# Conditioned trunk: attention, gated feed-forward, state-space mixer and routed experts

A Trainium2 kernel in raw Bass, and a series of changes to it. Each change is traced through the code, then its result is given.

The sync queue streams weight pieces through a ring of 14 slots, and the tensor queue takes them in the same order, announcing each by `piece_done`. Modulation rows are products of the conditioning vector; the vector queue turns them into the columns of `modc`, counted by `mod_taken` for groups taken straight from PSUM and by `late_turned` for groups computed in side segments of the feed-forward part. Each of the five norms runs in a circle of queues: squares on the scalar engine, `sums` on the tensor engine, the root on the scalar engine, `inv_rms` and the scaling on the vector engine, and, where a shift applies, `shift` back on the scalar engine. The expert part gathers tokens into blocks, runs seven rounds over the experts with block counts read at run time, and scatters the result into PSUM banks 4 to 7 for `residual(3, ...)`. All order between queues comes from semaphores.

## The inputs

The reference program's inputs, by name, type and shape:

~~~text
x: float32 [1, 256, 1024]
c: float32 [1, 1024]
positions: int32 [1, 256]
mod_w: float32 [2, 1024, 6144]
mod_b: float32 [2, 6144]
norm_mix_g: float32 [2, 1024]
norm_ffn_g: float32 [2, 1024]
ev_w_in: float32 [1, 1024, 3072]
ev_conv_w: float32 [1, 3, 512]
ev_w_out: float32 [1, 1024, 1024]
ffn_w_gate: float32 [1, 1024, 2816]
ffn_w_up: float32 [1, 1024, 2816]
ffn_w_down: float32 [1, 2816, 1024]
ssm_a_re: float32 [1, 64, 64]
ssm_a_im: float32 [1, 64, 64]
ssm_log_step: float32 [1, 64]
ssm_b_re: float32 [1, 64, 64, 16]
ssm_b_im: float32 [1, 64, 64, 16]
ssm_c_re: float32 [1, 64, 16, 64]
ssm_c_im: float32 [1, 64, 16, 64]
ssm_d: float32 [1, 1024]
glu_w: float32 [1, 1024, 2048]
glu_b: float32 [1, 2048]
moe_router_w: float32 [1, 1024, 8]
moe_router_b: float32 [1, 8]
moe_w_gate: float32 [1, 8, 1024, 3584]
moe_w_up: float32 [1, 8, 1024, 3584]
moe_w_down: float32 [1, 8, 3584, 1024]
final_norm_g: float32 [1024]
~~~

## The kernel

This version passes the check below. Parts that the changes do not touch are left out, as marked.

~~~python
from contextlib import ExitStack
import numpy as np
import concourse.bass as bass
from concourse import mybir
ALU = mybir.AluOpType
ACT = mybir.ActivationFunctionType
AX = mybir.AxisListType
F32 = mybir.dt.float32
I32 = mybir.dt.int32
P = 128
D = 1024
T = 256
NC = D // P
EPS = 1e-6
HEADS, HEAD = 8, 64
D_FF = 2816
D_FFE = 3584
EXPERTS = 8
FB = 256
FF_UNITS = D_FF // FB
ROUND = 512
ROUNDS = D_FFE // ROUND
BLK = 32
LEAST = 2
SLOT = 128
UPTO = [min(8 * (e + 1), 14 + 2 * e) if e else 8 for e in range(EXPERTS)]
MOST = UPTO[-1]
GATHERS = MOST * BLK // SLOT
GATHERED = [-(-n * BLK // SLOT) for n in UPTO]
GATHER_AT = [range(GATHERED[e - 1] if e else 0, GATHERED[e]) for e in range(EXPERTS)]
GU, DN = 2, 1
STEP = GU + DN
PAIRS = ROUNDS * EXPERTS * STEP
assert T <= 8 * BLK and MOST == 2 * T // BLK + LEAST * (EXPERTS - 2)
GROUPS, GCH, STATES = 64, 16, 64
LB = P // GCH
KB = T // LB
TILES = GROUPS * STATES // P
BATCHES = 4
BT = TILES // BATCHES
RING = 14
PIECE = 2048
W_IN, W_OUT, SSM, GLU = 12, 4, 3 * BATCHES, 8
MORE, MORE_AT = 2, EXPERTS * STEP
MOD_GROUPS = 24
GAP_MODS, ROUTER_MODS = range(19, 22), range(22, MOD_GROUPS)
DENSE = 2 * GAP_MODS.stop + W_IN + W_OUT + 3 * FF_UNITS
PRE = DENSE + SSM + GLU + 2 * len(ROUTER_MODS)
C_ID, C_ROT, C_ONE, C_TRI, C_BIAS, C_IOTA, C_REV, C_INV = 0, 240, 368, 496, 624, 1008, 1136, 1152
C_EPS, C_QUAD = 1153, 1154
C_THR, C_E1, C_E32, C_SID = 1155, 1161, 1169, 1185
C_SEL = 1213
C_ALL = 1341
K_C, K_MODB, K_GAIN, K_CONV, K_D, K_GLUB, K_ARE, K_AIM, K_LS, K_RB, K_RW = 0, 8, 104, 144, 156, 164, 180, 212, 244, 276, 292
K_ALL = 356
MAGIC = 12582912.0
PI_LOW = 3.1415925
def two_pi_parts():
    full = 2 * np.pi
    first = 6.28125
    second = float(np.float32(np.round((full - first) * 2 ** 20) / 2 ** 20))
    return first, second, float(np.float32(full - first - second))
def side_plan():
    uses = {("param", 0): 2, ("param", 1): 2, ("param", 2): 1, ("param", 3): 2, ("param", 4): 2}
    at = {}
    for q in range(BATCHES):
        for s in range(5):
            at.setdefault(5 + 7 * q + s, []).append(("param", q, s))
    segments = [n for n in range(3 * FF_UNITS + 1) if n != 2]
    free = [n for n in segments if n not in at and n < 3 * FF_UNITS]
    for g, n in zip(range(MOD_GROUPS // 2, GAP_MODS.start), free):
        at.setdefault(n, []).append(("rows", g, 0))
    plan, use = {}, 0
    for n in segments:
        for kind, i, s in at.get(n, []):
            plan.setdefault(n, []).append((kind, i, s, use))
            use += uses.get((kind, s), 1)
    return plan
PLAN = side_plan()
USE = {(kind, i, s): use for steps in PLAN.values() for kind, i, s, use in steps}
LATE_AT = {n: i for n, steps in PLAN.items() for kind, i, _, _ in steps if kind == "rows"}
assert list(LATE_AT.values()) == list(range(MOD_GROUPS // 2, GAP_MODS.start))
SIDE_USES = sum(2 if kind == "param" and i != 2 else 1 for steps in PLAN.values() for kind, _, i, _ in steps)
ROW_USES = [use for (kind, _, _), use in USE.items() if kind == "rows"]
def psum_count(use):
    return use + 1 - sum(u < use for u in ROW_USES)
def stream_order():
    def mod(a, b):
        return [("mod", i) for i in range(2 * a, 2 * b)]
    order = mod(0, 4) + [("in", w) for w in range(W_IN)] + mod(4, 10) + [("out", w) for w in range(W_OUT)] + mod(10, 12)
    def side(n):
        return [p for kind, g, _, _ in PLAN.get(n, []) if kind == "rows" for p in mod(g, g + 1)]
    for f in range(FF_UNITS):
        order += [("gate", f)] + side(3 * f) + [("up", f)] + side(3 * f + 1)
        if f:
            order += [("down", f - 1)] + side(3 * f + 2)
    return order + [("down", FF_UNITS - 1)] + mod(GAP_MODS.start, GAP_MODS.stop)
def pair_plan():
    plan, last, queue = [], {}, list(range(RING // 2))
    for n in range(PAIRS):
        if n < RING // 2:
            s = n
        elif MORE_AT <= n < MORE_AT + MORE:
            s = RING // 2 + n - MORE_AT
            queue.append(s)
        else:
            s = queue.pop(0)
            queue.append(s)
        plan.append((s, last.get(s)))
        last[s] = n
    return plan
PAIR_PLAN = pair_plan()
ORDER = stream_order()
AT = {key: n for n, key in enumerate(ORDER)}
assert len(ORDER) == DENSE
def trunk_kernel(nc, xt_in, pos_in, cols_in, consts_in, ssm_in, dense_in, expert_in, ssm_scr, out):
    ctx = ExitStack()
    with ctx:
        def sb(name, cols, dt=F32):
            return ctx.enter_context(nc.sbuf_tensor(name, [P, cols], dt))
        def sem(name):
            return ctx.enter_context(nc.semaphore(name))
        PS = ctx.enter_context(nc.psum_tensor("PS", [P, 8, 512], F32))
# ... lines 124 to 140 left out
        def chunked(b):
            return b.rearrange("p (c t) -> p c t", c=NC)
        A, B, H = chunked(buf_a), chunked(buf_b[:, :]), chunked(buf_h)
        def resid(k):
            return A if k < 2 else B
        def scratch(k):
            return B if k < 2 else A
# ... lines 148 to 154 left out
        def swap16(rows, a, b):
            at = C_SEL + 32 * (2 * a + b)
            return consts[rows, at:at + 32]
        o = 0
        def take(n):
            nonlocal o
            o += n
            assert o <= 10240
            return work[:, o - n:o]
# ... lines 164 to 187 left out
        def take(n):
            nonlocal o
            o += n
            assert o <= 1612
            return extra[:, o - n:o]
# ... lines 193 to 200 left out
        def gain(k):
            return cols[:, K_GAIN + 8 * k:K_GAIN + 8 * k + 8]
        def part(k, which):
            at = 48 * (k // 2) + 24 * (k % 2) + 8 * which
            return modc[:, at:at + 8]
# ... lines 206 to 208 left out
        def row_late(n):
            at = NC * 32 + P * (1 + n % 4)
            return ssm_par[:, at:at + P]
# ... lines 212 to 237 left out
        def slot(n):
            return ring[:, (n % RING) * PIECE:(n % RING + 1) * PIECE]
        def expert_at(rnd, e):
            return (rnd * EXPERTS + e) * STEP
        def pair_slot(n):
            s = PAIR_PLAN[n][0]
            if s < RING // 2:
                return ring[:, 2 * s * PIECE:(2 * s + 2) * PIECE]
            s -= RING // 2
            return more[:, 2 * s * PIECE:(2 * s + 2) * PIECE]
        def pair_sem(n):
            s = PAIR_PLAN[n][0]
            return ring_full[2 * s] if s < RING // 2 else (more_full0, more_full1)[s - RING // 2]
        def pair_full(n):
            s = PAIR_PLAN[n][0]
            dense_uses = sum(m % RING == 2 * s for m in range(PRE)) if s < RING // 2 else 0
            return pair_sem(n), 16 * (dense_uses + sum(PAIR_PLAN[m][0] == s for m in range(n + 1)))
        def mod_cell(g):
            return PS[:, 6 + g // 4 % 2, g % 4 * P:(g % 4 + 1) * P]
        def gap_cell(n):
            return PS[:, 3, n * P:(n + 1) * P]
        def blocks_upto(eng):
            return [eng.value_load(items[0:1, e:e + 1], min_val=LEAST * (e + 1), max_val=UPTO[e]) for e in range(EXPERTS)]
        block = ctx.enter_context(nc.Block())
        @block.sync
        def _(sp):
            def load(n, src):
                if n >= RING:
                    sp.wait_ge(piece_done, n - RING + 1)
                sp.dma_start(slot(n), src).then_inc(ring_full[n % RING], 16)
            for n in range(DENSE):
                load(n, dense_in[n])
            sp.wait_ge(bt_spilled, 16 * BATCHES)
            sp.wait_ge(ct_spilled, 16 * BATCHES)
            sp.wait_ge(t_spilled, 16 * BATCHES)
            for n in range(SSM):
                load(DENSE + n, ssm_scr[n])
            for n in range(GLU):
                load(DENSE + SSM + n, dense_in[DENSE + n])
            for n in range(2 * len(ROUTER_MODS)):
                load(DENSE + SSM + GLU + n, dense_in[DENSE + GLU + n])
            def load_pair(n):
                sp.dma_start(pair_slot(n), expert_in[n]).then_inc(pair_sem(n), 16)
            for n in range(RING // 2):
                sp.wait_ge(piece_done, 1 + max(m for m in range(PRE) if m % RING in (2 * n, 2 * n + 1)))
                load_pair(n)
            sp.wait_ge(items_ready, 1)
            upto = blocks_upto(sp)
            for n in range(RING // 2, PAIRS):
                prior = PAIR_PLAN[n][1]
                if prior is None:
                    sp.wait_ge(e_gather, GATHERS)
                    sp.wait_ge(spread_psum, 1)
                else:
                    step, k = divmod(prior, STEP)
                    rnd, e = divmod(step, EXPERTS)
                    sp.wait_ge(gu_done if k < GU else down_done, upto[e] + upto[-1] * rnd)
                load_pair(n)
        AT_BT, AT_T, AT_CT = DENSE, DENSE + BATCHES, DENSE + 2 * BATCHES
        AT_GLU = DENSE + SSM
        @block.tensor
        def _(pe):
            used = [0]
            def piece():
                n = used[0]
                pe.wait_ge(ring_full[n % RING], 16 * (n // RING + 1))
                used[0] += 1
                return slot(n)
            def k_chunks(w):
                return w.rearrange("p (c n) -> p c n", c=NC)
            def sums(k, bank):
                for cp in range(4):
                    pe.wait_ge(squares_ready, 4 * k + cp + 1)
                    for c in (2 * cp, 2 * cp + 1):
                        mm = pe.matmul(PS[:, bank, 0:T], ones, scratch(k)[:, c, :], start=(c == 0), stop=(c == NC - 1))
                mm.then_inc(sumsq_ready, 1)
            def mod_rows(g, to, cond=cond32):
                for h in range(2):
                    w = piece().rearrange("p (c q n) -> p c q n", c=4, q=4)
                    for c in range(4):
                        for q in range(4):
                            mm = pe.matmul(to[32 * q:32 * q + 32], cond[:, 32 * (4 * h + c):32 * (4 * h + c) + 32], w[:, c, q, :],
                                           start=(h == 0 and c == 0), stop=(h == 1 and c == 3), skip_group_check=True)
                    mm.then_inc(piece_done, 1)
            def spin(n, bank):
                for _ in range(n):
                    pe.matmul(PS[:, bank, 0:T], ident, consts[:, 0:T], start=True, stop=True)
            def dense(bank, moving, chunk_sem=None, chunk_base=0, chunks=1):
                w = k_chunks(piece())
                for j in range(2):
                    for c in range(NC):
                        if chunk_sem is not None and j == 0:
                            pe.wait_ge(chunk_sem, chunk_base + c // chunks + 1)
                        mm = pe.matmul(PS[:, bank, j * T:(j + 1) * T], w[:, c, j * P:(j + 1) * P], moving[:, c, :],
                                       start=(c == 0), stop=(c == NC - 1))
                mm.then_inc(piece_done, 1)
            pe.wait_ge(tables_loaded, 16)
            pe.wait_ge(cond_ready, 1)
# ... lines 336 to 339 left out
            def rope(s):
                pe.wait_ge(proj_act, s + 1)
                if s >= 2:
                    pe.wait_ge(rope_ready, s - 1)
                src = (qT, kT)[s // 2]
                pe.matmul(PS[:, 3 + s % 2, :], rot, src[:, (s % 2) * 512:(s % 2 + 1) * 512], start=True,
                          stop=True).then_inc(rope_psum, 1)
            for w in range(W_IN):
                if w >= 2:
# ... lines 349 to 353 left out
                if w in (4, 5):
                    wv = k_chunks(piece())
                    for tt in range(2):
                        for c in range(NC):
                            mm = pe.matmul(PS[:, bank, tt * T:(tt + 1) * T], H[:, c, tt * P:(tt + 1) * P], wv[:, c, :],
                                           start=(c == 0), stop=(c == NC - 1))
                    mm.then_inc(piece_done, 1)
                elif w == 0:
                    dense(bank, H, h_ready, 0)
# ... lines 363 to 366 left out
            def score(h):
# ... lines 368 to 373 left out
                pe.matmul(PS[:, bank, 128:384], qT[r0:r0 + 64, ch + 128:ch + 256], kT[r0:r0 + 64, ch:ch + 256],
                          start=True, stop=True).then_inc(scores_ready, 1)
            def turn(h):
                pe.wait_ge(probs_ready, h + 1)
# ... lines 378 to 417 left out
            def side_bank(u):
                if u >= 2:
                    pe.wait_ge(param_evac, u - 1)
                return 2 + u % 2
            def param_step(q, s, use):
# ... lines 423 to 442 left out
                if s in (3, 4):
                    pe.wait_ge(param_evac, USE["param", q, 2] + 1)
                    for half in range(2):
                        bank = side_bank(use + half)
# ... lines 447 to 452 left out
            def segment(n):
                for kind, i, s, use in PLAN.get(n, []):
                    if kind == "param":
                        param_step(i, s, use)
                    else:
                        mod_rows(i, PS[:, side_bank(use), 0:P], cond_late)
            def down(f):
                pe.wait_ge(hid_ready, f + 1)
                if f == 0:
                    pe.wait_ge(mod_taken, 3)
                w = piece()
                for j in range(2):
                    for n in range(NC):
                        mm = pe.matmul(PS[:, 4 + n // 2, (n % 2) * T:(n % 2 + 1) * T],
                                       w[:, j * D + n * P:j * D + (n + 1) * P],
                                       f_hid[:, (f % 2) * 512 + j * T:(f % 2) * 512 + (j + 1) * T],
                                       start=(f == 0 and j == 0 and n % 2 == 0), stop=(f == FF_UNITS - 1 and j == 1),
                                       skip_group_check=True)
                mm.then_inc(piece_done, 1)
            for f in range(FF_UNITS):
                if f:
# ... lines 474 to 483 left out
                if f:
                    down(f - 1)
                    segment(3 * f + 2)
            down(FF_UNITS - 1)
            segment(3 * FF_UNITS)
            sums(2, 0)
            pe.wait_ge(param_evac, SIDE_USES)
            for g in GAP_MODS:
                mod_rows(g, gap_cell(g - GAP_MODS.start), cond_late)
            pe.wait_ge(h_ready, 3 * NC)
            for gp in range(2):
                for bp in range(2):
                    for i in range(4):
                        rows = slice(32 * i, 32 * i + 32)
                        for j in range(4):
# ... lines 499 to 502 left out
                                           start=(bp == 0), stop=(bp == 1), skip_group_check=True)
                        if gp == 1 and bp == 1:
                            mm.then_inc(u_turned, 1)
            for q in range(BATCHES):
                w = piece().rearrange("p (t r m) -> p t r m", t=BT, r=2)
                pe.wait_ge(u_ready, 4)
                if q == 1:
                    pe.wait_ge(mod_taken, 4)
                if q >= 2:
                    pe.wait_ge(v_ready, 4 * (q - 1))
                for tl in range(BT):
                    s, i, more = 4 * q + tl // 2, 2 * (tl % 2), 1 + (tl < BT - 2)
                    for ri in range(2):
                        mm = pe.matmul(PS[:, 2 * (q % 2) + ri, tl * 64:(tl + more) * 64], w[:, tl, ri, :],
                                       U4[:, i:i + 2, s:s + more].rearrange("p i s k -> p s i k"), start=True, stop=True)
                mm.then_inc(piece_done, 1)
            def own(q, slot_, i):
                return PS[32 * i:32 * i + 32, 4 + q, slot_ * P:(slot_ + 1) * P]
            for q in range(BATCHES):
                w = piece().rearrange("p (g m) -> p g m", g=16)
                for s in range(4):
                    for i in range(4):
                        mm = pe.matmul(own(q, s, i), U4[:, i, 4 * q + s], w[:, 4 * s + i, :], start=(s == 0), stop=False,
                                       skip_group_check=True)
                mm.then_inc(piece_done, 1)
            for q in range(BATCHES):
                w = piece().rearrange("p (t r m) -> p t r m", t=BT, r=2)
                pe.wait_ge(xs_ready, 2 * (q + 1))
                for s in range(4):
                    for ri in range(2):
                        for i in range(4):
                            tl, rows = 2 * s + i // 2, slice(64 * (i % 2), 64 * (i % 2) + 64)
                            mm = pe.matmul(own(q, s, i), xs[rows, ri, BT * q + tl], w[rows, tl, ri, :], start=False,
                                           stop=(ri == 1), skip_group_check=True)
                mm.then_inc(piece_done, 1)
            for i in range(4):
                if i >= 2:
                    pe.wait_ge(x_updated, 16 + 2 * (i - 1))
                if i == 0:
                    dense(4, gT, gelu_ready, 0, 2)
                else:
                    dense(4 + i % 2, gT)
                dense(6 + i % 2, gT)
            sums(3, 0)
            for g in ROUTER_MODS:
                mod_rows(g, gap_cell(g - ROUTER_MODS.start), cond_late)
            for c in range(NC):
                pe.wait_ge(h_ready, 3 * NC + c + 1)
                for tt in range(2):
                    mm = pe.matmul(PS[:, 5, tt * 8:tt * 8 + 8], H[:, c, tt * P:(tt + 1) * P],
                                   cols[:, K_RW + 8 * c:K_RW + 8 * c + 8], start=(c == 0 and tt == 0), stop=(c == NC - 1),
                                   skip_group_check=True)
# ... lines 555 to 562 left out
            M = r[5]
# ... lines 564 to 566 left out
            pe.matmul(PS[:, 2, 16:24], ones, M[:, 0:8], start=True, stop=False)
            pe.matmul(PS[:, 2, 16:24], ones, M[:, 8:16], start=False, stop=True).then_inc(pos_ready, 1)
            def gather(g):
                pe.wait_ge(sel_ready, g + 1)
                if g >= 2:
                    pe.wait_ge(hg_ready, g - 1)
                bank = 6 - 2 * (g % 2)
                for c in range(NC):
                    for tt in range(2):
                        mm = pe.matmul(PS[:, bank + c // 4, (c % 4) * SLOT:(c % 4 + 1) * SLOT],
                                       h_tm[:, tt * D + c * P:tt * D + (c + 1) * P],
                                       sel[:, tt * MOST * BLK + g * SLOT:tt * MOST * BLK + (g + 1) * SLOT], start=(tt == 0), stop=(tt == 1))
                mm.then_inc(e_gather, 1)
            def spread_turn():
                pe.wait_ge(spread_ready, 1)
                pe.wait_ge(hg_ready, 4)
                for k in range(8):
                    mm = pe.transpose(PS[:, 4 + k // 4, (k % 4) * P:(k % 4 + 1) * P], spread[:, k * P:(k + 1) * P], ident)
                mm.then_inc(spread_psum, 1)
# ... lines 586 to 594 left out
            def e_down(at):
                for ch in range(4):
                    w = pair_slot(at + GU)[:, ch * D:(ch + 1) * D]
                    for q in range(4):
                        mm = pe.matmul(PS[32 * q:32 * q + 32, 1, 0:256], hidT[:, ch * BLK:(ch + 1) * BLK],
                                       w[:, q * 256:(q + 1) * 256], start=(ch == 0), stop=(ch == 3))
                mm.then_inc(down_done, 1)
            def scatter(first=False, last=False):
                for h in range(2):
                    for q in range(4):
                        rows = slice(BLK * q, BLK * q + BLK)
                        mm = pe.matmul(PS[:, 4 + q, h * T:(h + 1) * T], accb[rows, h * P:(h + 1) * P], gtb[rows, :],
                                       start=(first and h == 0), stop=last, skip_group_check=True)
                mm.then_inc(e_scat, 1)
            spin(9, 3)
            pe.wait_ge(htm_ready, 4)
            gather(0)
            gather(1)
            pe.wait_ge(items_ready, 1)
            upto = blocks_upto(pe)
            for rnd in range(ROUNDS):
# ... lines 616 to 653 left out
            e_down(expert_at(ROUNDS - 1, EXPERTS - 1))
            pe.wait_ge(gt_ready, upto[-1])
            scatter()
            pe.wait_ge(gt_ready, upto[-1] + 1)
            pe.wait_ge(acc_done, upto[-1] * ROUNDS + 1)
            scatter(last=True)
            spin(9, 2)
            sums(4, 0)
        @block.scalar
        def _(act):
            steps = [0]
            def copy(out_ap, in_ap):
                return act.activation(out_ap, in_ap, ACT.Copy)
            act.dma_start(cols[:, :], cols_in).then_inc(cols_loaded, 16)
            act.dma_start(consts[:, :], consts_in).then_inc(tables_loaded, 16)
            act.dma_start(buf_a, xt_in).then_inc(x_loaded, 16)
            act.wait_ge(cols_loaded, 16)
            act.activation(att_st[:, 0:8], cols[:, K_C:K_C + 8], ACT.Exp, scale=-1.0).then_inc(cond_exp, 1)
            act.activation(s_cols[0], cols[:, K_LS:K_LS + 32], ACT.Exp).then_inc(dt_ready, 1)
            def squares(k, wait):
                for cp in range(4):
                    wait(cp)
                    act.activation(scratch(k)[:, 2 * cp:2 * cp + 2, :], resid(k)[:, 2 * cp:2 * cp + 2, :],
                                   ACT.Square).then_inc(squares_ready, 1)
            def root(k, bank):
                act.wait_ge(sumsq_ready, k + 1)
                act.activation(stat[:, :], PS[:, bank, 0:T], ACT.Sqrt, scale=1.0 / D,
                               bias=consts[:, C_EPS:C_EPS + 1]).then_inc(rms_ready, 1)
            def shift(k, chunks=range(NC)):
                for c in chunks:
                    act.wait_ge(norm_ready, NC * k + c + 1)
                    act.activation(H[:, c, :], scratch(k)[:, c, :], ACT.Identity, bias=part(k, 0)[:, c:c + 1]).then_inc(h_ready, 1)
            def x_wait(k):
                return lambda cp: act.wait_ge(x_updated, 8 * (k - 1) + 2 * (cp + 1))
# ... lines 688 to 690 left out
            root(0, 0)
            act.wait_ge(piece_done, AT["mod", 5] + 1)
            act.dma_start(posi, pos_in.partition_broadcast(P).rearrange("p o t -> p (o t)")).then_inc(pos_loaded, 16)
            act.wait_ge(piece_done, AT["mod", 7] + 1)
            act.dma_start(ssm_par[:, :], ssm_in).then_inc(ssm_loaded, 16)
            shift(0)
            act.wait_ge(decay_arg, 1)
# ... lines 698 to 701 left out
            for w in (0, 1, 2, 3, 4, 5, 6, 7, 10, 11):
                act.wait_ge(piece_done, AT["in", w] + 1)
                src = PS[:, 1 + w % 2, :]
                if w < 4:
# ... lines 706 to 733 left out
            def param_take(u, out_ap, n, view=None):
                act.wait_ge(param_psum, psum_count(u))
                src = PS[:, 2 + u % 2, 0:n]
                copy(out_ap, src if view is None else view(src)).then_inc(param_evac, 1)
# ... lines 738 to 810 left out
            def take_gathered(g):
                act.wait_ge(e_gather, g + 1)
                bank = 6 - 2 * (g % 2)
                copy(hg[:, g * 1024:(g + 1) * 1024].rearrange("p (j c r) -> p c j r", j=4, c=NC),
                     PS[:, bank:bank + 2, :].rearrange("p b (c j r) -> p (b c) j r", c=4, j=4)).then_inc(hg_ready, 1)
            def silu():
                return act.activation(e_act_b, PS[:, 0, 0:SLOT], ACT.Silu)
# ... lines 818 to 846 left out
        def _(dve):
            steps = [0]
            def link(ins):
                steps[0] += 1
                ins.then_inc(dve_step, 1)
                dve.wait_ge(dve_step, steps[0])
            def tt(o_, a, b, op):
                return dve.tensor_tensor(o_, a, b, op)
# ... lines 855 to 870 left out
            def inv_rms(k):
                dve.wait_ge(rms_ready, k + 1)
                link(dve.reciprocal(stat[:, :], stat[:, :]))
            def gains(k):
                a = acol[:, 8 * k:8 * k + 8]
                link(dve.tensor_scalar(a, part(k, 1), 1.0, None, ALU.add))
                link(tt(a, a, gain(k), ALU.mult))
            def scaled(k):
                for c in range(NC):
                    dve.scalar_tensor_tensor(scratch(k)[:, c, :], resid(k)[:, c, :], acol[:, 8 * k + c:8 * k + c + 1], stat[:, :],
                                             ALU.mult, ALU.mult).then_inc(norm_ready, 1)
            def mod_add(to, n, turned):
                return tt(modc[:, to:to + n], turned[:, 0:32 * n:32], mod_bT[:, to:to + n], ALU.add)
            def mod_take(first, last, turned):
                dve.wait_ge(piece_done, AT["mod", 2 * last + 1] + 1)
                g = first
                while g <= last:
                    upto = min(last, g // 4 * 4 + 3)
                    s = dve.transpose(turned[:, (g - first) * P:(upto + 1 - first) * P],
                                      PS[:, 6 + g // 4 % 2, g % 4 * P:(upto % 4 + 1) * P])
                    g = upto + 1
                link(s)
                mod_add(4 * first, 4 * (last + 1 - first), turned).then_inc(mod_taken, 1)
            def gap_take(groups, pieces, turned):
                dve.wait_ge(piece_done, pieces)
                link(dve.transpose(turned, PS[:, 3, 0:len(groups) * P]))
                mod_add(4 * groups.start, 4 * len(groups), turned).then_inc(mod_taken, 1)
            def mod_late(g):
                dve.wait_ge(param_evac, USE["rows", g, 0] + 1)
                if g > MOD_GROUPS // 2:
                    dve.wait_ge(late_turned, 2 * (g - MOD_GROUPS // 2))
                dve.transpose(mod_turned, row_late(g)).then_inc(late_turned, 1)
                dve.wait_ge(late_turned, 2 * (g - MOD_GROUPS // 2) + 1)
                mod_add(4 * g, 4, mod_turned).then_inc(late_turned, 1)
            inv_rms(0)
            mod_take(0, 3, rtmp)
            dve.wait_ge(mod_taken, 1)
            gains(0)
            scaled(0)
# ... lines 910 to 939 left out
            def tmp3(n):
                return sco[:, 0:TILES * n].rearrange("p (t n) -> p t n", n=n)
            def wide(a, n):
                return a.unsqueeze(2).broadcast_to([P, TILES, n])
# ... lines 944 to 947 left out
            for n in (1, 2, 4):
                cmul(fp_re[:, :, n:2 * n], fp_im[:, :, n:2 * n], fp_re[:, :, 0:n], fp_im[:, :, 0:n],
                     wide(fp_re[:, :, n - 1], n), wide(fp_im[:, :, n - 1], n), tmp3(n))
            dve.tensor_copy(cond_late, cond32).then_inc(cond_moved, 1)
            dve.tensor_copy(s_cols[14], aim).then_inc(powers_ready, 1)
            cmul(w_re, w_im, cos_a, sin_a, cos_a, sin_a, t1)
# ... lines 954 to 1004 left out
            def head_pair(j):
                dve.wait_ge(pv_ready, 2 * j + 2)
                dve.tensor_copy(H[:, j, :], PS[:, 1 + j % 2, 0:T]).then_inc(attn_out, 1)
# ... lines 1008 to 1027 left out
            def residual(k, ch, src):
                return dve.scalar_tensor_tensor(resid(k)[:, ch, :], src, part(k, 2)[:, ch:ch + 1], resid(k)[:, ch, :],
                                                ALU.mult, ALU.add)
            mod_take(4, 9, sco)
            dve.wait_ge(mod_taken, 2)
            for w in range(W_OUT):
                dve.wait_ge(piece_done, AT["out", w] + 1)
                for j in range(2):
                    residual(0, 2 * w + j, PS[:, 3 + w % 2, j * T:(j + 1) * T]).then_inc(x_updated, 1)
# ... lines 1037 to 1040 left out
            def block_inputs(q):
                if q == 0:
                    dve.wait_ge(reversed_ready, 1)
                else:
                    dve.wait_ge(param_psum, psum_count(USE["param", q - 1, 2]))
                ts = slice(BT * q, BT * (q + 1))
                def v4(a):
                    return a.rearrange("p (t b c) -> p t b c", t=BT, b=LB)
                o_re, o_im, tmp = v4(bsm[:, 0:1024]), v4(bsm[:, 1024:2048]), v4(buf_b[:, 0:1024])
                pr, pi = [a[:, ts, :].unsqueeze(3).broadcast_to([P, BT, LB, GCH]) for a in (rp_re, rp_im)]
                br, bi = [a[:, ts, :].unsqueeze(2).broadcast_to([P, BT, LB, GCH]) for a in (bb_re, bb_im)]
                tt(o_re, pr, br, ALU.mult)
                link(tt(tmp, pi, bi, ALU.mult))
                link(tt(o_re, o_re, tmp, ALU.subtract))
                tt(o_im, pr, bi, ALU.mult)
                link(tt(tmp, pi, br, ALU.mult))
                tt(o_im, o_im, tmp, ALU.add).then_inc(bsm_ready, 1)
            for f in range(FF_UNITS):
                dve.wait_ge(piece_done, AT["up", f] + 1)
                dve.wait_ge(gate_act, f + 1)
                if f >= 2:
                    dve.wait_ge(piece_done, AT["down", f - 2] + 1)
                tt(f_hid[:, (f % 2) * 512:(f % 2 + 1) * 512], f_act, PS[:, 1, :], ALU.mult).then_inc(hid_ready, 1)
                if f == 0:
                    block_inputs(0)
                for n in LATE_AT:
                    if 3 * (f - 1) < n <= 3 * f:
                        mod_late(LATE_AT[n])
                for q in range(1, BATCHES):
                    if (5 + 7 * (q - 1) + 2) // 3 + 1 == f:
                        block_inputs(q)
            dve.wait_ge(piece_done, AT["down", FF_UNITS - 1] + 1)
            dve.wait_ge(ct_ready, BATCHES)
            dve.wait_ge(bsm_ready, BATCHES)
            for n in range(NC):
                def blocked(a):
                    return a.rearrange("p (k b) -> p b k", b=LB)
                dve.scalar_tensor_tensor(B[:, n, :].rearrange("p (b k) -> p b k", b=LB),
                                         blocked(PS[:, 4 + n // 2, (n % 2) * T:(n % 2 + 1) * T]),
                                         part(1, 2)[:, n:n + 1], blocked(A[:, n, :]), ALU.mult, ALU.add).then_inc(x_updated, 1)
            dve.wait_ge(mod_taken, 3)
            for n in LATE_AT:
                if n > 3 * (FF_UNITS - 1):
                    mod_late(LATE_AT[n])
            dve.wait_ge(late_turned, 2 * len(LATE_AT))
            gains(2)
            inv_rms(2)
            scaled(2)
            gap_take(GAP_MODS, DENSE, ssm_par[:, NC * 32:NC * 32 + len(GAP_MODS) * P])
            dve.wait_ge(mod_taken, 4)
            gains(3)
            for i in range(2, 4):
                dve.wait_ge(u_turned, i + 1)
                dve.tensor_copy(ust[:, i * 512:(i + 1) * 512], PS[:, 4 + i, :]).then_inc(u_ready, 1)
            dtab = pows[:, 0:1024].rearrange("p (t k) -> p t k", k=KB)
            link(dve.tensor_copy(dtab, wide(m8[:, :], KB)))
            link(dve.memset(dtab[:, :, 0:1], 0.0))
# ... lines 1098 to 1101 left out
                def both(a):
                    return a[:, at].unsqueeze(1).broadcast_to([P, 2, 256])
# ... lines 1104 to 1118 left out
            for half in range(2):
                dve.wait_ge(piece_done, AT_CT + 2 * half + 2)
                dve.transpose(
                    y_sb[:, half * 1024:(half + 1) * 1024].rearrange("p (c b k) -> p c b k", c=4, b=LB),
# ... lines 1123 to 1127 left out
            for i in range(4):
                dve.wait_ge(piece_done, AT_GLU + 2 * i + 1)
                dve.wait_ge(sig_ready, i + 1)
                for j in range(2):
                    s = sig[:, (i % 2) * 512 + j * T:(i % 2) * 512 + (j + 1) * T]
                    bias = cols[:, K_GLUB + 2 * i + j:K_GLUB + 2 * i + j + 1]
                    link(dve.scalar_tensor_tensor(s, PS[:, 4 + i % 2, j * T:(j + 1) * T], bias, s, ALU.add, ALU.mult))
                    residual(2, 2 * i + j, s).then_inc(x_updated, 1)
            inv_rms(3)
            scaled(3)
            gap_take(ROUTER_MODS, PRE, reps[:, 0:len(ROUTER_MODS) * P])
            def v2(a):
                return a.rearrange("p (t e) -> p t e", e=EXPERTS)
            def wide2(a):
                return a.unsqueeze(2).broadcast_to([P, 2, EXPERTS])
            logit, eq, first, rest, second, M, place = r
            def best(src, onehot, mx, at):
                link(dve.tensor_reduce(mx, v2(src), AX.X, ALU.max))
                link(tt(v2(eq), v2(src), wide2(mx), ALU.is_equal))
                link(tt(eq, eq, rev, ALU.mult))
                link(dve.tensor_reduce(at, v2(eq), AX.X, ALU.max))
                link(tt(v2(onehot), v2(rev), wide2(at), ALU.is_equal))
# ... lines 1150 to 1166 left out
            link(dve.tensor_tensor_scan(run, ones[:, 0:8], few, 0.0, ALU.mult, ALU.add))
            tt(items[:, 0:EXPERTS], run, consts[:, C_E1:C_E1 + 8], ALU.add).then_inc(items_ready, 1)
            link(tt(ahead, run, few, ALU.subtract))
            dve.wait_ge(picked_ready, 1)
# ... lines 1171 to 1184 left out
                        link(s)
                for t_ in range(2):
                    part_of = sel[:, t_ * MOST * BLK + g * SLOT:t_ * MOST * BLK + (g + 1) * SLOT]
                    at = places[:, g * SLOT:(g + 1) * SLOT]
                    s = dve.scalar_tensor_tensor(part_of, at, slot_of[1][:, t_:t_ + 1], part_of, ALU.is_equal, ALU.add)
                s.then_inc(sel_ready, 1)
            for k, src in enumerate((slot_of[0], slot_of[1], r2[6], r2[7])):
                for t_ in range(2):
                    s = dve.tensor_scalar(spread[:, (2 * k + t_) * P:(2 * k + t_ + 1) * P], ones, src[:, t_:t_ + 1], None, ALU.mult)
            s.then_inc(spread_ready, 1)
            def col(a, at):
                return a[:, bass.ds(at, 1)]
            def wide_block(a, j):
                return a[:, bass.ds(j * 256, 256)]
            def gate_hid():
                return tt(e_hid_b, e_act_b, PS[:, 0, SLOT:2 * SLOT], ALU.mult)
            def turn_hid():
                return dve.transpose(hidT, e_hid_b)
            def keep(dst, rnd):
                if rnd == 0:
                    return dve.tensor_copy(dst, PS[:, 1, 0:256])
                return tt(dst, dst, PS[:, 1, 0:256], ALU.add)
            def gate_rows(j):
                sid = col(consts, j + C_SID)
                dve.scalar_tensor_tensor(gtb, reps[:, 0:256], sid, reps[:, 512:768], ALU.is_equal, ALU.mult)
                dve.scalar_tensor_tensor(gtmp, reps[:, 256:512], sid, reps[:, 768:1024], ALU.is_equal, ALU.mult).then_inc(gate_part, 1)
                dve.wait_ge(gate_part, j + 1)
                tt(gtb, gtb, gtmp, ALU.add).then_inc(gt_ready, 1)
            def keep_last(j):
                tt(accb, wide_block(acc, j), PS[:, 1, 0:256], ALU.add).then_inc(acc_done, 1)
            dve.wait_ge(items_ready, 1)
            blocks = dve.value_load(items[0:1, EXPERTS - 1:EXPERTS], min_val=LEAST * EXPERTS, max_val=MOST)
            for rnd in range(ROUNDS):
                dve.wait_ge(silu_ready, blocks * rnd + 1 if rnd else 1)
                if rnd:
                    dve.wait_ge(hidT_ready, blocks * rnd)
# ... lines 1221 to 1224 left out
                else:
                    dve.nop().then_inc(acc_done, 1)
                dve.wait_ge(e_hid, blocks * rnd + 1 if rnd else 1)
                turn_hid().then_inc(hidT_ready, 1)
                if rnd == ROUNDS - 1:
# ... lines 1230 to 1246 left out
            dve.wait_ge(down_done, blocks * ROUNDS)
            dve.wait_ge(e_scat, blocks + 1)
            keep_last(blocks - 1)
            dve.wait_ge(gt_ready, blocks)
            gate_rows(blocks - 1)
            dve.wait_ge(e_scat, blocks + 2)
            dve.wait_ge(mod_taken, 5)
            for q in range(4):
                for h in range(2):
                    s = residual(3, 2 * q + h, PS[:, 4 + q, h * T:(h + 1) * T])
                s.then_inc(e_x, 1)
            inv_rms(4)
            for c in range(NC):
# ... lines 1260 to 1262 left out
        def _(pool):
            steps = [0]
            def link(ins):
                steps[0] += 1
                ins.then_inc(pool_step, 1)
                pool.wait_ge(pool_step, steps[0])
            def tt(o_, a, b, op):
                return pool.tensor_tensor(o_, a, b, op)
# ... lines 1271 to 1283 left out
            for q in range(BATCHES):
                ts = slice(BT * q, BT * (q + 1))
                if q:
                    pool.wait_ge(param_psum, psum_count(USE["param", q - 1, 2]))
                for g in range(2):
                    rows = slice(64 * g, 64 * g + 64)
# ... lines 1290 to 1314 left out
            def load_block(j):
                return pool.tensor_copy(hbuf, hg[:, bass.ds(j * 256, 256)])
# ... lines 1317 to 1334 left out
def shape_constants():
# ... lines 1336 to 1354 left out
    t[:, C_REV:C_REV + 16] = np.tile(8 - np.arange(8), 2)
# ... lines 1356 to 1364 left out
    t[:, C_E32:C_E32 + 16] = np.tile(LEAST * BLK * np.arange(8), 2)
    t[:, C_SID:C_SID + MOST] = BLK * np.arange(MOST)[None, :] + np.arange(P)[:, None] % BLK
    return t
def kernel(x, c, positions, mod_w, mod_b, norm_mix_g, norm_ffn_g, ev_w_in, ev_conv_w, ev_w_out, ffn_w_gate, ffn_w_up,
# ... lines 1369 to 1372 left out
    def columns(a):
        return np.asarray(a).reshape(-1, P).T
    def rows_in(w):
        w = np.asarray(w)
        return w.reshape(NC, P, w.shape[1] // FB, FB).transpose(2, 1, 0, 3).reshape(-1, P, PIECE)
    def rows_down(w):
        w = np.asarray(w)
        return w.reshape(w.shape[0] // FB, 2, P, D).transpose(0, 2, 1, 3).reshape(-1, P, PIECE)
    def states(a):
        a = np.asarray(a)[np.arange(GROUPS).reshape(2, 4, 4, 2).transpose(0, 3, 1, 2).ravel()]
        a = a.reshape((TILES, P) + a.shape[2:])
        return np.moveaxis(a, 0, 1).reshape(P, -1)
    by = {
        "mod": np.asarray(mod_w).reshape(2, 2, 4, P, MOD_GROUPS // 2, 4, 4, 32).transpose(0, 4, 1, 3, 2, 6, 5, 7).reshape(-1, P, PIECE),
        "in": rows_in(np.asarray(ev_w_in)[0])[[0, 1, 2, 3, 4, 5, 8, 9, 10, 11, 6, 7]],
        "out": rows_in(np.asarray(ev_w_out)[0]), "gate": rows_in(np.asarray(ffn_w_gate)[0]),
        "up": rows_in(np.asarray(ffn_w_up)[0]), "down": rows_down(np.asarray(ffn_w_down)[0]),
    }
    glu = rows_in(np.asarray(glu_w)[0])[[0, 4, 1, 5, 2, 6, 3, 7]]
    dense_stream = np.concatenate([by[k][i:i + 1] for k, i in ORDER] + [glu, by["mod"][2 * ROUTER_MODS.start:]])
    w_g, w_u, w_d = [np.asarray(a)[0] for a in (moe_w_gate, moe_w_up, moe_w_down)]
    def quarters(w):
        return w.reshape(EXPERTS, NC, P, ROUNDS, 4, P).transpose(3, 0, 2, 1, 4, 5)
    first = np.stack([quarters(w_g), quarters(w_u)], axis=5).reshape(ROUNDS, EXPERTS, P, GU, 2 * PIECE).transpose(0, 1, 3, 2, 4)
    last = w_d.reshape(EXPERTS, ROUNDS, 4, 4, BLK, D).transpose(1, 0, 2, 4, 3, 5)
    last = last.reshape(ROUNDS, EXPERTS, P, DN, 2 * PIECE).transpose(0, 1, 3, 2, 4)
    expert_stream = np.concatenate([first, last], axis=2).reshape(-1, P, 2 * PIECE)
    mix_g, ffn_g = np.asarray(norm_mix_g), np.asarray(norm_ffn_g)
    small = np.concatenate([
# ... lines 1402 to 1405 left out
        np.broadcast_to(np.tile(np.asarray(moe_router_b)[0], 2), (P, 16)),
# ... lines 1407 to 1417 left out
    args = [nc.dram_tensor(n, a.shape, mybir.dt.from_np(a.dtype), kind="ExternalInput").ap() for n, a in arrays.items()]
    ssm_scr = nc.dram_tensor("ssm_scratch", (SSM, P, PIECE), F32, kind="Internal").ap()
    out = nc.dram_tensor("out_t", (P, NC * T), F32, kind="ExternalOutput").ap()
# ... lines 1421 to 1424 left out
~~~

## The check

Each version is built for the chip and then run in the instruction-level simulator with its race detector on. The run must end, and the outputs must be finite and agree with the reference within bounds. A version can fail by a data race (a PSUM bank conflict among them), a semaphore race, a deadlock, NaN or inf, wrong values, a read of memory that it has not written, or a refusal by the build. The simulator fills memory that was never written with NaN and refuses most reads of bytes that still belong to an earlier tile.

## Change 1, to the kernel above

~~~diff
--- before.py
+++ after.py
@@ -1135,7 +1135,6 @@
                     residual(2, 2 * i + j, s).then_inc(x_updated, 1)
             inv_rms(3)
             scaled(3)
-            gap_take(ROUTER_MODS, PRE, reps[:, 0:len(ROUTER_MODS) * P])
             def v2(a):
                 return a.rearrange("p (t e) -> p t e", e=EXPERTS)
             def wide2(a):
~~~

The change deletes the vector queue's call `gap_take(ROUTER_MODS, PRE, reps[:, 0:len(ROUTER_MODS) * P])` after `scaled(3)` and leaves the rest as it was. Two things are to be checked: whether `mod_taken` still reaches the 5 that `dve.wait_ge(mod_taken, 5)` asks for, and whether the columns of `modc` that `residual(3, ...)` reads through `part(3, 2)` are still written.

`mod_taken` rises by one at the end of each `mod_take` and `gap_take`. `mod_take(0, 3, rtmp)` gives 1, `mod_take(4, 9, sco)` gives 2, groups 10 and 11 give the 3 that `down` asks for, and `gap_take(GAP_MODS, ...)` gives the 4 awaited on the line after it. The deleted call was the fifth. The vector queue therefore stops at `dve.wait_ge(mod_taken, 5)` with the count at 4, and the missing increment could come only from that same queue.

Behind the wait stand the four `e_x` increments and the last update of `B`. `sums(4, 0)` waits for `squares_ready` at 4 * 4 + 1 = 17, the first square of `resid(4)`, which is `B`. `inv_rms(4)` needs that sum and is itself queued behind the stopped wait. Nothing behind the wait can run.

`part(3, 2)` starts at 48 + 24 + 16 = 88, so it is columns 88 to 95, groups 22 and 23. The deleted `mod_add` wrote them; `mod_late` covers only groups 12 to 18. Reading them unwritten is a second fault, but those reads lie behind the wait, so the deadlock is met first.

Verdict: it deadlocks.

Result: the version deadlocked.

~~~text
DeadlockException: Deadlock detected!
simulate(): machine quiescent with 55 timeline(s) still parked — deadlock:
  core 0 I-10603: parked on DeviceAcquire { device: Engine { engine: PE, component: WAIT_STAGE }, role: OTHER, parts: DeviceParts { mask: 65535, mode: 0 } }
  core 0 I-10603: parked on SemWait { wait: SyncWait { sync_type: semaphore, id: 134, ant_name: Some("squares_ready"), wait_mode: sem_ge_imm, wait_value: Some(17), wait_reg: None }, receive_overhead_ns: 29 }
  core 0 I-10604: parked on DeviceAcquire { device: Engine { engine: PE, component: WAIT_STAGE }, role: OTHER, parts: DeviceParts { mask: 65535, mode: 0 } }
  core 0 I-10606: parked on DeviceAcquire { device: Engine { engine: PE, component: WAIT_STAGE }, role: OTHER, parts: DeviceParts { mask: 65535, mode: 0 } }
[cut]
~~~

## Change 2, to the kernel above

~~~diff
--- before.py
+++ after.py
@@ -43,9 +43,8 @@
 W_IN, W_OUT, SSM, GLU = 12, 4, 3 * BATCHES, 8
 MORE, MORE_AT = 2, EXPERTS * STEP
 MOD_GROUPS = 24
-GAP_MODS, ROUTER_MODS = range(19, 22), range(22, MOD_GROUPS)
-DENSE = 2 * GAP_MODS.stop + W_IN + W_OUT + 3 * FF_UNITS
-PRE = DENSE + SSM + GLU + 2 * len(ROUTER_MODS)
+DENSE = 2 * MOD_GROUPS + W_IN + W_OUT + 3 * FF_UNITS
+PRE = DENSE + SSM + GLU
 C_ID, C_ROT, C_ONE, C_TRI, C_BIAS, C_IOTA, C_REV, C_INV = 0, 240, 368, 496, 624, 1008, 1136, 1152
 C_EPS, C_QUAD = 1153, 1154
 C_THR, C_E1, C_E32, C_SID = 1155, 1161, 1169, 1185
@@ -68,7 +67,7 @@
             at.setdefault(5 + 7 * q + s, []).append(("param", q, s))
     segments = [n for n in range(3 * FF_UNITS + 1) if n != 2]
     free = [n for n in segments if n not in at and n < 3 * FF_UNITS]
-    for g, n in zip(range(MOD_GROUPS // 2, GAP_MODS.start), free):
+    for g, n in zip(range(MOD_GROUPS // 2, MOD_GROUPS), free):
         at.setdefault(n, []).append(("rows", g, 0))
     plan, use = {}, 0
     for n in segments:
@@ -79,8 +78,7 @@
 PLAN = side_plan()
 USE = {(kind, i, s): use for steps in PLAN.values() for kind, i, s, use in steps}
 LATE_AT = {n: i for n, steps in PLAN.items() for kind, i, _, _ in steps if kind == "rows"}
-assert list(LATE_AT.values()) == list(range(MOD_GROUPS // 2, GAP_MODS.start))
-SIDE_USES = sum(2 if kind == "param" and i != 2 else 1 for steps in PLAN.values() for kind, _, i, _ in steps)
+assert list(LATE_AT.values()) == list(range(MOD_GROUPS // 2, MOD_GROUPS))
 ROW_USES = [use for (kind, _, _), use in USE.items() if kind == "rows"]
 def psum_count(use):
     return use + 1 - sum(u < use for u in ROW_USES)
@@ -94,7 +92,7 @@
         order += [("gate", f)] + side(3 * f) + [("up", f)] + side(3 * f + 1)
         if f:
             order += [("down", f - 1)] + side(3 * f + 2)
-    return order + [("down", FF_UNITS - 1)] + mod(GAP_MODS.start, GAP_MODS.stop)
+    return order + [("down", FF_UNITS - 1)]
 def pair_plan():
     plan, last, queue = [], {}, list(range(RING // 2))
     for n in range(PAIRS):
@@ -254,8 +252,6 @@
             return pair_sem(n), 16 * (dense_uses + sum(PAIR_PLAN[m][0] == s for m in range(n + 1)))
         def mod_cell(g):
             return PS[:, 6 + g // 4 % 2, g % 4 * P:(g % 4 + 1) * P]
-        def gap_cell(n):
-            return PS[:, 3, n * P:(n + 1) * P]
         def blocks_upto(eng):
             return [eng.value_load(items[0:1, e:e + 1], min_val=LEAST * (e + 1), max_val=UPTO[e]) for e in range(EXPERTS)]
         block = ctx.enter_context(nc.Block())
@@ -274,8 +270,6 @@
                 load(DENSE + n, ssm_scr[n])
             for n in range(GLU):
                 load(DENSE + SSM + n, dense_in[DENSE + n])
-            for n in range(2 * len(ROUTER_MODS)):
-                load(DENSE + SSM + GLU + n, dense_in[DENSE + GLU + n])
             def load_pair(n):
                 sp.dma_start(pair_slot(n), expert_in[n]).then_inc(pair_sem(n), 16)
             for n in range(RING // 2):
@@ -487,9 +481,7 @@
             down(FF_UNITS - 1)
             segment(3 * FF_UNITS)
             sums(2, 0)
-            pe.wait_ge(param_evac, SIDE_USES)
-            for g in GAP_MODS:
-                mod_rows(g, gap_cell(g - GAP_MODS.start), cond_late)
+            spin(16, 1)
             pe.wait_ge(h_ready, 3 * NC)
             for gp in range(2):
                 for bp in range(2):
@@ -506,8 +498,6 @@
             for q in range(BATCHES):
                 w = piece().rearrange("p (t r m) -> p t r m", t=BT, r=2)
                 pe.wait_ge(u_ready, 4)
-                if q == 1:
-                    pe.wait_ge(mod_taken, 4)
                 if q >= 2:
                     pe.wait_ge(v_ready, 4 * (q - 1))
                 for tl in range(BT):
@@ -544,8 +534,7 @@
                     dense(4 + i % 2, gT)
                 dense(6 + i % 2, gT)
             sums(3, 0)
-            for g in ROUTER_MODS:
-                mod_rows(g, gap_cell(g - ROUTER_MODS.start), cond_late)
+            spin(9, 3)
             for c in range(NC):
                 pe.wait_ge(h_ready, 3 * NC + c + 1)
                 for tt in range(2):
@@ -891,10 +880,6 @@
                     g = upto + 1
                 link(s)
                 mod_add(4 * first, 4 * (last + 1 - first), turned).then_inc(mod_taken, 1)
-            def gap_take(groups, pieces, turned):
-                dve.wait_ge(piece_done, pieces)
-                link(dve.transpose(turned, PS[:, 3, 0:len(groups) * P]))
-                mod_add(4 * groups.start, 4 * len(groups), turned).then_inc(mod_taken, 1)
             def mod_late(g):
                 dve.wait_ge(param_evac, USE["rows", g, 0] + 1)
                 if g > MOD_GROUPS // 2:
@@ -1069,7 +1054,7 @@
                 for q in range(1, BATCHES):
                     if (5 + 7 * (q - 1) + 2) // 3 + 1 == f:
                         block_inputs(q)
-            dve.wait_ge(piece_done, AT["down", FF_UNITS - 1] + 1)
+            dve.wait_ge(piece_done, DENSE)
             dve.wait_ge(ct_ready, BATCHES)
             dve.wait_ge(bsm_ready, BATCHES)
             for n in range(NC):
@@ -1082,13 +1067,11 @@
             for n in LATE_AT:
                 if n > 3 * (FF_UNITS - 1):
                     mod_late(LATE_AT[n])
-            dve.wait_ge(late_turned, 2 * len(LATE_AT))
+            dve.wait_ge(late_turned, MOD_GROUPS)
             gains(2)
+            gains(3)
             inv_rms(2)
             scaled(2)
-            gap_take(GAP_MODS, DENSE, ssm_par[:, NC * 32:NC * 32 + len(GAP_MODS) * P])
-            dve.wait_ge(mod_taken, 4)
-            gains(3)
             for i in range(2, 4):
                 dve.wait_ge(u_turned, i + 1)
                 dve.tensor_copy(ust[:, i * 512:(i + 1) * 512], PS[:, 4 + i, :]).then_inc(u_ready, 1)
@@ -1135,7 +1118,6 @@
                     residual(2, 2 * i + j, s).then_inc(x_updated, 1)
             inv_rms(3)
             scaled(3)
-            gap_take(ROUTER_MODS, PRE, reps[:, 0:len(ROUTER_MODS) * P])
             def v2(a):
                 return a.rearrange("p (t e) -> p t e", e=EXPERTS)
             def wide2(a):
@@ -1250,7 +1232,6 @@
             dve.wait_ge(gt_ready, blocks)
             gate_rows(blocks - 1)
             dve.wait_ge(e_scat, blocks + 2)
-            dve.wait_ge(mod_taken, 5)
             for q in range(4):
                 for h in range(2):
                     s = residual(3, 2 * q + h, PS[:, 4 + q, h * T:(h + 1) * T])
@@ -1389,7 +1370,7 @@
         "up": rows_in(np.asarray(ffn_w_up)[0]), "down": rows_down(np.asarray(ffn_w_down)[0]),
     }
     glu = rows_in(np.asarray(glu_w)[0])[[0, 4, 1, 5, 2, 6, 3, 7]]
-    dense_stream = np.concatenate([by[k][i:i + 1] for k, i in ORDER] + [glu, by["mod"][2 * ROUTER_MODS.start:]])
+    dense_stream = np.concatenate([by[k][i:i + 1] for k, i in ORDER] + [glu])
     w_g, w_u, w_d = [np.asarray(a)[0] for a in (moe_w_gate, moe_w_up, moe_w_down)]
     def quarters(w):
         return w.reshape(EXPERTS, NC, P, ROUNDS, 4, P).transpose(3, 0, 2, 1, 4, 5)
~~~

The change moves modulation groups 19 to 23 into the feed-forward side segments, after groups 12 to 18, drops `gap_take` and its waits, and puts `spin` calls in the gaps. Two things are to be checked: whether `late_turned` reaches `MOD_GROUPS` only once every late group is in `modc`, and whether `PS` banks 1 to 3 are drained before `spin` and the state matmuls overwrite them without `param_evac` at `SIDE_USES`.

`side_plan` has 33 segments, 0 to 33 without 2. Parameter steps take 20 of them, and 12 below 33 stay free: 0, 1, 3, 4, 10, 11, 17, 18, 24, 25, 31, 32. Groups 12 to 23 fill these. `mod_late` runs ten times in the unit loop and twice after it, each run raising `late_turned` on its transpose and again on its `mod_add`, and each later run starts at `2 * (g - MOD_GROUPS // 2)`. The value 24 thus comes with the `mod_add` of group 23, ahead of both `gains`.

In the feed-forward part bank 1 is last read by the `f_hid` product at f = 10, which raises `hid_ready` to the 11 that `down(10)` awaits before `spin(16, 1)`.

The side uses number 36 + 12 = 48, and group 23 is use 47. `mod_late(23)` waits for `param_evac` at 48 in front of `scaled(2)`; its `norm_ready` releases `shift`, and the state matmuls wait for `h_ready` at 24, so banks 2 and 3 are drained. The added `spin(9, 3)` follows `xs_ready` at 8 and `sums(3, 0)`, where the kernel above already wrote the router rows into bank 3. The remaining `mod_taken` waits need at most 3.

Verdict: it passes the check.

Result: the version passed the check.

## Change 3, to the kernel above

~~~diff
--- before.py
+++ after.py
@@ -1188,6 +1188,7 @@
                     at = places[:, g * SLOT:(g + 1) * SLOT]
                     s = dve.scalar_tensor_tensor(part_of, at, slot_of[1][:, t_:t_ + 1], part_of, ALU.is_equal, ALU.add)
                 s.then_inc(sel_ready, 1)
+            gap_take(ROUTER_MODS, PRE, accb)
             for k, src in enumerate((slot_of[0], slot_of[1], r2[6], r2[7])):
                 for t_ in range(2):
                     s = dve.tensor_scalar(spread[:, (2 * k + t_) * P:(2 * k + t_ + 1) * P], ones, src[:, t_:t_ + 1], None, ALU.mult)
~~~

The change adds a second `gap_take(ROUTER_MODS, PRE, accb)` on the vector queue after the `sel` loop and keeps the earlier call. Two things are to be checked: whether `PS` bank 3 still holds the `ROUTER_MODS` rows, with no `spin(9, 3)` write before or during the added read, and whether `dve.wait_ge(mod_taken, 5)` still covers the last write of `modc` before `residual(3, ...)`.

The router rows are written to `PS[:, 3, 0:256]` by `mod_rows`, whose last piece brings `piece_done` to `PRE`, 117. Later on the tensor queue come the two products that raise `pos_ready`, and right after them `spin(9, 3)`: nine matmuls into `PS[:, 3, 0:T]`, the same 256 columns. They carry no `then_inc`; the next count raised behind them is `e_gather`.

The added `gap_take` waits only for `piece_done` at 117, met long before `spin`, and then transposes bank 3. Nothing in that wait separates the read from the nine writes, so the vector read and the tensor writes meet unordered in one bank and all four quadrants. The PSUM page of the Trainium skill says such accesses, if they fall at the same time, are not arbitrated and raise an error on the chip too.

`mod_taken` stands at 4 after `GAP_MODS`, 5 after the kept call and 6 after the added one. `dve.wait_ge(mod_taken, 5)` is already met by the kept call and does not cover the new write of columns 88 to 95. If `spin` has landed, that write takes products of `ident` and `consts` in place of the rows. This second fault lies behind the race.

Verdict: it fails with a data race.

Result: the version failed with a data race.

~~~text
PsumBankConflict: PSUM bank conflict (core 0): DVE READ(PS) and the earlier PE WRITE(PS) both use PSUM bank 3, partitions 0-31, and nothing orders them: the earlier instruction is PE instruction #2298 and engine DVE is only synchronized with PE instructions through #2289. Two engines may not access one 2048-byte PSUM bank within the same 32-partition quadrant at the same time, reads included and whether or not their bytes overlap (here partitions 0-127 on PE and 0-127 on DVE): the bank is one single-ported RAM per partition and the hardware does not arbitrate. On trn2 the NEFF runs to completion and NRT reports TRAINIUM_NC_ERROR_TYPE_PSUM_COLLISION (NRT_EXEC_COMPLETED_WITH_ERR, code 1004), a colliding read can return corrupted data and a colliding Activation or DVE write is mostly dropped; measured for every pairing of a PE write, an Activation read or write and a DVE read or write in one block, clean across quadrants and across banks. Order the two with a semaphore wait, or put them on different banks. (neuron-cc's scheduler fences such pairs, in a pass concourse does not run; Tile serializes the accesses to each PSUM bank.)
[cut]
~~~

## Change 4, on top of change 2

~~~diff
--- before.py
+++ after.py
@@ -313,9 +313,6 @@
                             mm = pe.matmul(to[32 * q:32 * q + 32], cond[:, 32 * (4 * h + c):32 * (4 * h + c) + 32], w[:, c, q, :],
                                            start=(h == 0 and c == 0), stop=(h == 1 and c == 3), skip_group_check=True)
                     mm.then_inc(piece_done, 1)
-            def spin(n, bank):
-                for _ in range(n):
-                    pe.matmul(PS[:, bank, 0:T], ident, consts[:, 0:T], start=True, stop=True)
             def dense(bank, moving, chunk_sem=None, chunk_base=0, chunks=1):
                 w = k_chunks(piece())
                 for j in range(2):
@@ -481,7 +478,6 @@
             down(FF_UNITS - 1)
             segment(3 * FF_UNITS)
             sums(2, 0)
-            spin(16, 1)
             pe.wait_ge(h_ready, 3 * NC)
             for gp in range(2):
                 for bp in range(2):
@@ -534,7 +530,6 @@
                     dense(4 + i % 2, gT)
                 dense(6 + i % 2, gT)
             sums(3, 0)
-            spin(9, 3)
             for c in range(NC):
                 pe.wait_ge(h_ready, 3 * NC + c + 1)
                 for tt in range(2):
@@ -595,7 +590,6 @@
                         mm = pe.matmul(PS[:, 4 + q, h * T:(h + 1) * T], accb[rows, h * P:(h + 1) * P], gtb[rows, :],
                                        start=(first and h == 0), stop=last, skip_group_check=True)
                 mm.then_inc(e_scat, 1)
-            spin(9, 3)
             pe.wait_ge(htm_ready, 4)
             gather(0)
             gather(1)
@@ -646,7 +640,6 @@
             pe.wait_ge(gt_ready, upto[-1] + 1)
             pe.wait_ge(acc_done, upto[-1] * ROUNDS + 1)
             scatter(last=True)
-            spin(9, 2)
             sums(4, 0)
         @block.scalar
         def _(act):
~~~

The change removes the helper `spin` and its four printed calls from the tensor queue, leaving the waits and matmuls around them. Two things are to be checked: whether no later read or accumulating matmul in `PS` banks 1, 2 and 3 depends on data or written-bits that `spin` left, and whether every ordering around those gaps is held by semaphores such as `h_ready`, `htm_ready` and `squares_ready` alone.

Each removed matmul wrote columns 0 to 255 of one bank with `start=True, stop=True`. The state matmuls that fill banks 0 to 3 after `spin(16, 1)` also use `start=True`; `e_down` opens bank 1 with `start=(ch == 0)`, and the sum in `PS[:, 2, 16:24]` opens with `start=True`. By the PSUM page of the Trainium skill such a first matmul clears the bits and overwrites, so neither data nor bits of `spin` reach a result. Gathers and scatters use banks 4 to 7, `sums(4, 0)` uses bank 0, and no printed line uses bank 3 after the `spin(9, 3)` calls.

`spin` held no wait and no `then_inc`, so every count keeps its value. `down(10)` awaited `hid_ready` at 11, raised by the last reader of bank 1. `h_ready` at 24 follows `scaled(2)`, which stands behind `late_turned` at 24 and, through `mod_late(23)`, `param_evac` at 48; banks 2 and 3 are empty then.

The router products wait for `h_ready` at 25 to 32, `gather(0)` for `htm_ready` at 4 and `sel_ready` at 1, and `sums(4, 0)` for `squares_ready` at 17 to 20. Each wait still precedes its own matmul.

Verdict: it passes the check.

Result: the version passed the check.

## Change 5, to the kernel above

~~~diff
--- before.py
+++ after.py
@@ -1082,13 +1082,11 @@
             for n in LATE_AT:
                 if n > 3 * (FF_UNITS - 1):
                     mod_late(LATE_AT[n])
-            dve.wait_ge(late_turned, 2 * len(LATE_AT))
+            dve.wait_ge(late_turned, MOD_GROUPS)
             gains(2)
+            gains(3)
             inv_rms(2)
             scaled(2)
-            gap_take(GAP_MODS, DENSE, ssm_par[:, NC * 32:NC * 32 + len(GAP_MODS) * P])
-            dve.wait_ge(mod_taken, 4)
-            gains(3)
             for i in range(2, 4):
                 dve.wait_ge(u_turned, i + 1)
                 dve.tensor_copy(ust[:, i * 512:(i + 1) * 512], PS[:, 4 + i, :]).then_inc(u_ready, 1)
@@ -1135,7 +1133,6 @@
                     residual(2, 2 * i + j, s).then_inc(x_updated, 1)
             inv_rms(3)
             scaled(3)
-            gap_take(ROUTER_MODS, PRE, reps[:, 0:len(ROUTER_MODS) * P])
             def v2(a):
                 return a.rearrange("p (t e) -> p t e", e=EXPERTS)
             def wide2(a):
~~~

The change removes both `gap_take` calls and the vector queue's wait for `mod_taken` at 4, moves `gains(3)` ahead of `inv_rms(2)`, and waits for `late_turned` at `MOD_GROUPS`. Two things are to be checked: whether the groups in `LATE_AT` raise `late_turned` to `MOD_GROUPS`, and whether `modc` for `GAP_MODS` and `ROUTER_MODS` is written and `mod_taken` reaches the 4 and 5 still waited for.

`LATE_AT` holds the groups of `range(MOD_GROUPS // 2, GAP_MODS.start)`, 12 to 18, which is seven. Each `mod_late` raises `late_turned` twice, so the count ends at 14. The new line asks for `MOD_GROUPS`, 24. All raises of this count come from `mod_late` calls on the vector queue in front of the wait, so the queue parks there for good.

`scaled(2)` stands behind it, and `norm_ready` stays at the 16 of two norms. The first step of `shift(2)` on the scalar queue waits for 8 * 2 + 1 = 17. `h_ready` therefore stays at 16, and the tensor queue, after the `GAP_MODS` rows, waits for `3 * NC`, 24. The state products never start, and the vector queue cannot be released by anyone.

`GAP_MODS` and `ROUTER_MODS` are groups 19 to 23, columns 76 to 95 of `modc`; both deleted calls were their writers. `gains(3)` reads 80 to 87 unwritten, and `mod_taken` stops at 3, below the tensor queue's 4 and the vector queue's 5. These faults lie behind the parked `late_turned` wait, so it is met first.

Verdict: it deadlocks.

Result: the version deadlocked.

~~~text
DeadlockException: Deadlock detected!
simulate(): machine quiescent with 56 timeline(s) still parked — deadlock:
  core 0 I-10909: parked on SemWait { wait: SyncWait { sync_type: semaphore, id: 137, ant_name: Some("norm_ready"), wait_mode: sem_ge_imm, wait_value: Some(17), wait_reg: None }, receive_overhead_ns: 8 }
  core 0 I-10911: parked on DeviceAcquire { device: Engine { engine: Activation, component: WAIT_STAGE }, role: OTHER, parts: DeviceParts { mask: 65535, mode: 0 } }
  core 0 I-10913: parked on DeviceAcquire { device: Engine { engine: Activation, component: WAIT_STAGE }, role: OTHER, parts: DeviceParts { mask: 65535, mode: 0 } }
  core 0 I-10915: parked on DeviceAcquire { device: Engine { engine: Activation, component: WAIT_STAGE }, role: OTHER, parts: DeviceParts { mask: 65535, mode: 0 } }
[cut]
~~~
